# Block with state-space and convolution branches, then a gated feed-forward network

A Trainium2 kernel in Tile, and a series of changes to it. Each change is traced through the code, then its result is given.

The kernel normalises 512 tokens, runs a convolution branch and a state-space branch, mixes them through the `wo` product with a residual, and ends with a gated feed-forward part whose `gu` products are formed from seven half-size products per pair of weight tiles. Most weights stream through the five-slot `raw` ring in the order of `ORDER`, and each operand is split into a high and a low part so that `mm3` can form one product from three matmuls. `residual(t)` and `transposed(t)` turn each 128-token tile of the `wo` result into the `mov` operands, while `prep_a` and `prep_s` prepare the first feed-forward weights. Tile inserts the semaphores and the slot waits; `not_before`, `in_order` and `tc.issue_after` add order edges on top, and `hold` names the instructions behind which weight preparation is held.

## The kernel

This version passes the check below. Parts that the changes do not touch are left out, as marked.

~~~python
from contextlib import ExitStack
import numpy as np
import concourse.bass as bass
import concourse.tile as tile
from concourse import mybir
from concourse._compat import with_exitstack
from concourse.masks import make_identity, make_upper_triangular
F32 = mybir.dt.float32
F32R = mybir.dt.float32r
BF16 = mybir.dt.bfloat16
AF = mybir.ActivationFunctionType
ALU = mybir.AluOpType
PSUM = bass.MemoryType.PSUM
DRAM = bass.MemoryType.DRAM
P = 128
T = 512
NT = T // P
D = 1024
NK = D // P
DI = 2 * D
H = 32
HD = 64
G = 8
HG = H // G
GW = DI // G
KC = 31
KS = 4
FF = 2816
NF = FF // P
RMS_EPS = 1e-6
LN_EPS = 1e-5
OFF_Z = 2 * D
OFF_XBC = OFF_Z + DI
OFF_B = OFF_XBC + DI
OFF_C = OFF_B + G * P
OFF_DT = OFF_C + G * P
OFF_GATE = OFF_DT + H
PRM = [
# ... lines 39 to 51 left out
PRM_OFF = {}
# ... lines 53 to 56 left out
PRM_W = _o
FPG = PRM_OFF["ffn_pre_g"]
RAW_BUFS = 5
W_BUFS = 5
W_AHEAD = 3
NS = 9
EARLY = 4
DT2 = 6
VA_BUFS = 10
WARM = 8
RAW_AHEAD = 3
EARLY_U = 4
DMA_EVERY = 2
DMA_FROM = 8
ADD_LO = (2, 3, 4) + tuple(range(7, FF // P, 2))
GU_AHEAD = 5
MOV_AT = 192
S_AHEAD = 5
TAPS_GLU = 12
TAPS = (6, 14, 18, 20, 20, 20, 20, 20)
TAPS_GATE = 5
ORDER = []
for _j in range(NK):
    ORDER += [("zd", _i) for _i in range(3)] if _j == EARLY else []
    ORDER += [("val", _j), ("glu", _j)]
for _g in range(G):
    _so = [("so", 2 * _g - 6 + _i) for _i in range(4)] if _g % 2 and _g > 1 else []
    ORDER += [("x", 2 * _g), ("x", 2 * _g + 1), ("B", _g)] + _so[:2] + [("C", _g)] + _so[2:]
    ORDER += [("z", 0), ("z", 1)] if _g == 1 else [("zz", 2 * _g - 4 + _i) for _i in range(4)] if _g and _g % 2 == 0 else []
ORDER += [("gs", _i) for _i in range(6)] + [("so", 2 * G - 4 + _i) for _i in range(4)]
ORDER += [("gs", _i) for _i in range(6, NK)] + [("gc", _i) for _i in range(NK)] + [("pw", _i) for _i in range(NK)]
ORDER += [("wo", _i) for _i in range(NK)]
ORDER += [("gu", 2 * _i) for _i in range(EARLY_U)] + [("gu", 2 * _i + 1) for _i in range(EARLY_U)]
ORDER += [("gu", _i) for _i in range(2 * EARLY_U, 2 * NF)]
NS2 = 5
KS2 = 4 * NS2
STEPS = []
for _s in (
    "P0 P1 T0 P2 S0 T1 P3 S1 T2 S2 P4 T3",
    "p0 S3 p1 T4 p2 S4 p3 p4 Q0 Q1 Q2 q0",
    "q1 Q3 q2 Q4 q3 s0 s1 s2 s3",
):
    STEPS += [(_w[0], int(_w[1:])) for _w in _s.split()]
BLOCKS = {"P": ((1, 0),), "T": ((1, 1),), "S": ((1, 2),), "p": ((1, 3),), "Q": ((2, 1), (2, 2))}
for _n, _j in STEPS:
    ORDER += [("wd", _j)] if _n == "k" else [(f"w{_r}", 4 * _j + _b) for _r, _b in BLOCKS.get(_n, ())]
ORDER += [("wd", _i) for _i in range(KS2, NF)]
ZZ_LAST = [("zz", 4 * _p + 3) for _p in range(G // 2 - 1)]
def b3(ap, n):
    return ap.unsqueeze(len(ap.shape)).to_broadcast(list(ap.shape) + [n])
@with_exitstack
def block_kernel(ctx: ExitStack, tc: tile.TileContext, x, xT, x0, prm, hp, gp, w, out):
    nc = tc.nc
    act, dve, pe, pool = nc.scalar, nc.vector, nc.tensor, nc.gpsimd
    cp = ctx.enter_context(tc.tile_pool(name="const", bufs=1))
    wp = ctx.enter_context(tc.tile_pool(name="wts", bufs=1))
    sm = ctx.enter_context(tc.tile_pool(name="small", bufs=1))
    place = ctx.enter_context(tc.tile_pool(name="place", bufs=1))
    place.tile([P, 40], F32, name="place")
    raws, split, more_raw = {}, {}, []
    late = {}
    seq = {key: n for n, key in enumerate(ORDER)}
    GU = range(seq["gu", 0], seq["w1", 0])
    def w_raw(n):
        if n < len(ORDER) and n not in raws and late.get(n, True) is not None:
            if n in late:
                raws[n] = late[n]
            elif more_raw and n >= GU[0] and n % 7 < 2:
                raws[n] = more_raw[0].tile([P, 1024], F32, tag="raw2", bufs=2, name=f"raw{n}")
            else:
                raws[n] = wp.tile([P, 1024], F32, tag="raw", bufs=RAW_BUFS, name=f"raw{n}")
            tc.keep_in_program_order(nc.sync.dma_start(raws[n], w[n]))
    def w_part(n, c):
        (hi, lo), src = split[n], raws[n]
        act.copy(hi[:, c], src[:, c])
        after_zz = n > 5 and ORDER[n - 2] in ZZ_LAST
        if n % DMA_EVERY == DMA_EVERY - 1 and DMA_FROM < n < seq[("gc", 0)] and not after_zz:
            act.activation(lo[:, c], hi[:, c].bitcast(F32), AF.Copy, scale=-1.0)
            mark["lo"] = pool.dma_start(lo[:, c], w[n][:, c].bitcast(F32R), accum_op=ALU.add)
        else:
            mark["wlo"] = dve.tensor_tensor(out=lo[:, c], in0=src[:, c], in1=hi[:, c].bitcast(F32), op=ALU.subtract)
    def w_split(n, pool_=None, tags=None, bufs=2, parts=1):
        if n in split or n >= len(ORDER):
            return
        for r in range(n, n + RAW_AHEAD):
            w_raw(r)
        tags, bufs = (tags, bufs) if tags else (("whi", "wlo"), W_BUFS)
        split[n] = [(pool_ or wp).tile([P, 1024], F32R, tag=tg, bufs=bufs, name=f"{tg}_{n}") for tg in tags]
        if parts == 1:
            w_part(n, slice(0, 1024))
    def w_get(*key, ahead=W_AHEAD):
        n = seq[key]
        for m in range(n, n + ahead + 1):
            w_split(m)
        return split[n]
    mark = {}
    def not_before(ins, first):
        edge = mybir.DependencyInfo(mybir.DependencyClass.NoSync, mybir.DependencyReason.DATA)
        tc.add_manual_dep(ins.ins, first.ins.name, edge, reason="spread")
    def mm3(ps, lh, ll, rh, rl, start, stop, more=False):
        mark["pe"] = pe.matmul(ps, lh, rh, start=start, stop=False, skip_group_check=more)
        pe.matmul(ps, lh, rl, start=False, stop=False, skip_group_check=more)
        mark["pe3"] = pe.matmul(ps, ll, rh, start=False, stop=stop, skip_group_check=more)
        return mark["pe"]
    def power(out_, in_, mul, add, n):
        m = sm.tile([P, n], F32, tag=f"pm{n}", bufs=2, name="pm")
        pool.tensor_scalar(out=m, in0=in_, scalar1=mul, scalar2=add, op0=ALU.mult, op1=ALU.add)
        pool.tensor_tensor(out=out_, in0=m, in1=neg_half[:, :n], op=ALU.pow)
    ident = cp.tile([P, P], F32, name="ident")
    make_identity(nc, ident)
    neg_half = cp.tile([P, 4], F32, name="neg_half")
    pool.memset(neg_half, -0.5)
    prm_t = cp.tile([P, PRM_W], F32, name="prm_t")
    def col(name, i):
        o = PRM_OFF[name] + i
        return prm_t[:, o : o + 1]
    mid = ctx.enter_context(ExitStack())
    mix = ctx.enter_context(ExitStack())
    hp_pool = mix.enter_context(tc.tile_pool(name="hT", bufs=1, side="right"))
    hhi = hp_pool.tile([P, NK, T], F32R, tag="hi", name="hhi")
    hlo = hp_pool.tile([P, NK, T], F32R, tag="lo", name="hlo")
    hp_pool.tile([P, 80], F32, name="hT_place")
    def proj(ps, wt, rhs=None, ks=slice(0, NK)):
        wh, wl = wt
        rhi, rlo = rhs or ([hhi[:, k, :] for k in range(NK)], [hlo[:, k, :] for k in range(NK)])
        for k in range(NK)[ks]:
            c = slice(k * P, (k + 1) * P)
            mm3(ps, wh[:, c], wl[:, c], rhi[k], rlo[k], k == 0, k == NK - 1)
    sp = mid.enter_context(tc.tile_pool(name="mid", bufs=1))
    def va_tile(name):
        return sp.tile([P, T], F32, tag="va", bufs=VA_BUFS, name=name)
    def sg_tile(name):
        return sp.tile([P, T], F32, tag="sg", bufs=5, name=name)
    br = ctx.enter_context(ExitStack())
    ssd = br.enter_context(tc.tile_pool(name="ssd", bufs=1))
    dr = br.enter_context(tc.tile_pool(name="dr", bufs=1, space=DRAM))
    psp = ctx.enter_context(tc.tile_pool(name="banks", bufs=1, space=PSUM))
    turn = {}
    def in_turn(kind, first, n, name):
        i = turn[kind] = turn.get(kind, -1) + 1
        return psp.tile([P, T], F32, tag=f"bank{(first + i % n) % 8}", name=name)
    def yd_tile(n, name):
        return psp.tile([P, T], F32, tag=f"bank{n}", name=name)
    def aux_tile(name):
        return in_turn("aux", 2, 3, name)
    def mm_tile(name):
        return in_turn("mm", 5, 3, name)
    def glu_tile(name):
        return in_turn("glu", 5, 5, name)
    def xbc_tile(name):
        return ssd.tile([P, T], F32, tag="xbc", bufs=7, name=name)
    def flat(a):
        return a.rearrange("p a b -> p (a b)")
    def in_order(ins):
        return tc.keep_in_program_order(ins)
    woken = ssd.tile([P, GW], F32, tag="jk", name="woken")[:, :P]
    dve.memset(woken, 0.0)
    warm = cp.tile([P, 1], F32, name="warm")
# ... lines 215 to 218 left out
    x0g = ssd.tile([P, 3 * GW], F32, tag="yo", name="x0g")
    pre_g = x0g[:, T : T + NK]
    xk = [x0g[:, :T]] + [xbc_tile(f"xT{k}") for k in range(1, NK)]
    ehi = [sp.tile([P, T], F32R, tag=f"so{k}", name=f"ehi{k}") for k in range(NK)]
    eL = [ssd.tile([P, 4, T], F32R, tag="L", bufs=2, name=f"elo{k}") for k in range(2)]
    elo = [eL[k // 4][:, k % 4, :] for k in range(NK)]
    parts = {0: slice(0, 256), 2: slice(256, 512), 4: slice(512, 1024)}
    for n in range(3):
        raws[n] = wp.tile([P, 1024], F32, tag="raw", bufs=RAW_BUFS, name=f"raw{n}")
    def load(c):
        for n in range(3):
            in_order(nc.sync.dma_start(raws[n][:, c], w[n][:, c]))
# ... lines 231 to 238 left out
    hp_t = ssd.tile([P, 3, H], F32, name="hp_t")
    in_order(nc.sync.dma_start(hp_t, hp))
    ones = ssd.tile([P, P], F32, name="ones")
    pool.memset(ones, 1.0)
    ssq = ssd.tile([P, T], F32, tag="xdt", name="ssq")
    def split_x(k):
        e_ = dve.scalar_tensor_tensor(
            out=elo[k], in0=xk[k], scalar=pre_g[:, k : k + 1], in1=ehi[k].bitcast(F32), op0=ALU.mult, op1=ALU.subtract,
        )
        if k in parts:
            not_before(e_, mark["wlo"])
# ... lines 250 to 266 left out
    rb = sp.tile([P, T], F32, tag="rb", name="rb")
    nrm = sm.tile([P, NT], F32, tag="nrm", name="nrm")
    dgs = []
    def norm_x():
        ps = aux_tile("pss")
        for t in range(NT):
            pe.matmul(ps[:, t : t + 1], ssq[:, t * P : (t + 1) * P], ones[:, :1], start=True, stop=True)
        act.copy(nrm, ps[:, :NT])
        power(nrm, nrm, 1.0 / D, RMS_EPS, NT)
        for t in range(NT):
            dgs.append(va_tile(f"dg{t}")[:, :P])
            dve.tensor_scalar(out=dgs[t], in0=ident, scalar1=nrm[:, t : t + 1], scalar2=None, op0=ALU.mult)
    def norm_to_all():
        ps = aux_tile("prb")
        with tc.issue_after(mark["pe"].ins):
            for t in range(NT):
                pe.matmul(ps[:, t * P : (t + 1) * P], ones, dgs[t], start=True, stop=True)
        act.copy(rb, ps)
    def norm_h():
        for k in range(NK):
            hk = va_tile(f"hk{k}")
            dve.scalar_tensor_tensor(out=hk, in0=xk[k], scalar=col("pre_g", k), in1=rb, op0=ALU.mult, op1=ALU.mult)
            act.copy(hhi[:, k, :], hk)
            dve.tensor_tensor(out=hlo[:, k, :], in0=hk, in1=hhi[:, k, :].bitcast(F32), op=ALU.subtract)
    tri = ssd.tile([P, P], F32, name="tri")
    make_upper_triangular(nc, tri, 1.0, diag=True)
    CH = NT * H
    dtt = ssd.tile([P, NT, H], F32, name="dtt")
    nacs = ssd.tile([P, NT, H], F32, name="nacs")
    eacs = ssd.tile([P, NT, H], F32, name="eacs")
    dec = ssd.tile([P, NT, H], F32, name="dec")
    cd = ssd.tile([P, NT, H], F32, name="cd")
    scr = dr.tile([H, NT, P], F32, name="scr")
    scratch = ssd.tile([P, 8, CH], F32, tag="y", bufs=2, name="scratch")
# ... lines 301 to 335 left out
    def by_table(ins):
        if "table" in mark:
            not_before(ins, mark["table"])
        mark["table"] = ins
    def make_L(g, first=None):
        L = ssd.tile([P, HG, NT, P], F32, tag="L", bufs=2, name=f"L{g}")
# ... lines 342 to 357 left out
    def conv_some(n):
        for _ in range(min(n, len(taps))):
            not_before(taps.pop(0)(), mark["pe"])
    def tap(j, d):
        def go():
            if d == 0:
                va.append(va_tile(f"a{j}"))
                return act.activation(
                    va[j], vs[j], AF.Identity, scale=col("dw_w", j * KC + KC - 1), bias=col("dw_b", j)
                )
            return dve.scalar_tensor_tensor(
                out=va[j][:, d:], in0=vs[j][:, : T - d], scalar=col("dw_w", j * KC + KC - 1 - d),
                in1=va[j][:, d:], op0=ALU.mult, op1=ALU.add,
            )
        return go
    st = {}
    def proj_z0():
        z = ssd.tile([P, NT, GW], F32, tag="z", bufs=1, name="z0")
# ... lines 376 to 386 left out
    def gated(j, pv, pg, early):
        v, sg = va_tile(f"v{j}"), sg_tile(f"sg{j}")
        if early:
            dve.tensor_tensor(out=sg, in0=pg, in1=rb, op=ALU.mult)
            act.activation(sg, sg, AF.Sigmoid, bias=col("glu_b", NK + j))
            dve.tensor_tensor(out=v, in0=pv, in1=rb, op=ALU.mult)
            dve.scalar_tensor_tensor(out=v, in0=v, scalar=col("glu_b", j), in1=sg, op0=ALU.add, op1=ALU.mult)
        else:
            act.activation(sg, pg, AF.Sigmoid, bias=col("glu_b", NK + j))
            dve.scalar_tensor_tensor(out=v, in0=pv, scalar=col("glu_b", j), in1=sg, op0=ALU.add, op1=ALU.mult)
        vs.append(v)
        taps.extend([tap(j, d) for d in range(KC)])
    for j in range(NK):
# ... lines 400 to 402 left out
        if j == DT2:
            running_sums()
            L = {0: make_L(0)}
# ... lines 406 to 439 left out
    def conv4(ps, i, name):
        a = xbc_tile(name)
        act.activation(a, ps, AF.Identity, scale=col("ssm_w", i * KS + KS - 1), bias=col("ssm_b", i))
        for d in range(1, KS):
            dve.scalar_tensor_tensor(
                out=a[:, d:], in0=ps[:, : T - d], scalar=col("ssm_w", i * KS + KS - 1 - d),
                in1=a[:, d:], op0=ALU.mult, op1=ALU.add,
            )
        by_table(act.activation(a, a, AF.Silu))
        return a
    def proj_x(g, e):
        ps = mm_tile(f"px{g}_{e}")
        proj(ps, w_get("x", 2 * g + e))
        st.setdefault(g, {})[f"x{e}"] = conv4(ps, 2 * g + e, f"x{g}_{e}")
    def proj_bc(g, n):
        ps = mm_tile(f"p{n}{g}")
        proj(ps, w_get(n, g))
        st[g][n] = conv4(ps, (2 if n == "B" else 3) * G + g, f"{n}{g}")
    def proj_z1():
        z = ssd.tile([P, NT, GW], F32, tag="z", bufs=1, name="z1")
# ... lines 460 to 471 left out
    def proj_zz(g):
        z = ssd.tile([P, NT, GW], F32, tag="z", bufs=1, name=f"z{g}")
# ... lines 474 to 491 left out
    def s1(g):
        s = st[g]
        hs = slice(HG * g, HG * (g + 1))
        xdt = ssd.tile([P, NT, HG, HD], F32, tag="xdt", name=f"xdt{g}")
        y = ssd.tile([P, NT, HG, HD], F32, tag="y", bufs=2, name=f"y{g}")
        xdec = ssd.tile([P, NT - 1, HG, HD], F32, tag="xdec", name=f"xdec{g}")
# ... lines 498 to 514 left out
        BT = ssd.tile([P, NT - 1, P], F32, tag="BT", name=f"BT{g}")
# ... lines 516 to 520 left out
        L = s["L"].rearrange("p h c l -> p h (c l)")
        dve.tensor_tensor(out=L, in0=L, in1=ps.unsqueeze(1).to_broadcast([P, HG, T]), op=ALU.mult)
        s.update(xdt=xdt, y=y, xdec=xdec, BT=BT)
    def s2(g):
        s = st[g]
        hs = slice(HG * g, HG * (g + 1))
        prev = ssd.tile([P, NT - 1, HG, HD], F32, tag="prev", name=f"prev{g}")
        tmp = ssd.tile([P, HG, HD], F32, tag="ptmp", bufs=2, name=f"ptmp{g}")
# ... lines 529 to 545 left out
    def s3(g):
# ... lines 547 to 558 left out
        yo = ssd.tile([P, NT - 1, HG, HD], F32, tag="yo", name=f"yo{g}")
# ... lines 560 to 574 left out
        ss = ssd.tile([P, NT], F32, tag="ss", bufs=2, name=f"ss{g}")
        rs = ssd.tile([P, NT], F32, tag="rs", bufs=2, name=f"rs{g}")
        for c in range(NT):
            jk = ssd.tile([P, GW], F32, tag="jk", name="jk")
# ... lines 579 to 583 left out
    def s4(g):
        s = st[g]
        yz = s["y"].rearrange("p c h d -> p c (h d)")
        if g % 2 == 0:
            ys[g // 2] = [ssd.tile([P, 4, T], F32R, tag=f"y{n}", name=f"y{n}{g}") for n in "hl"]
# ... lines 589 to 612 left out
    so = [sp.tile([P, T], F32, tag=f"so{i}", name=f"so{i}") for i in range(NK)]
# ... lines 614 to 644 left out
    def gate(n, i, out_, taps_=TAPS_GATE):
        ps = mm_tile(f"p{n}{i}")
        proj(ps, w_get(n, i))
        act.activation(out_, ps, AF.Sigmoid, bias=col("gate_b", i + (NK if n == "gs" else 0)))
        gates[n, i] = out_
        conv_some(taps_)
    def mul_s(i):
        dve.tensor_tensor(out=so[i], in0=so[i], in1=gates["gs", i], op=ALU.mult)
# ... lines 653 to 669 left out
    vp = mid.enter_context(tc.tile_pool(name="vT", bufs=1))
    vhi = vp.tile([P, NK, T], F32R, name="vhi")
    vlo = vp.tile([P, NK, T], F32R, name="vlo")
    gc = vp.tile([P, NK, T], F32, name="gc")
    def ln(t):
        tok = slice(t * P, (t + 1) * P)
        st6 = vp.tile([P, 2, 6], F32, tag="st6", bufs=2, name=f"st6{t}")
        mv = vp.tile([P, 2], F32, tag="mv", bufs=2, name=f"mv{t}")
        rs = vp.tile([P, 1], F32, tag="lrs", bufs=2, name=f"lrs{t}")
# ... lines 679 to 685 left out
        for b in range(2):
            xn = vp.tile([P, T], F32, tag="xn", bufs=6, name=f"lxn{t}_{b}")
# ... lines 688 to 691 left out
    def ln_back(t):
        tok = slice(t * P, (t + 1) * P)
        for b in range(2):
            xn = lxn[t, b]
            ps = aux_tile(f"pv{t}_{b}")
            for j in range(4):
                pe.transpose(ps[:, j * P : (j + 1) * P], xn[:, j * P : (j + 1) * P], ident)
            for j in range(4):
                k = 4 * b + j
                act.activation(
                    va[k][:, tok], ps[:, j * P : (j + 1) * P], AF.Silu, scale=col("ln_g", k), bias=col("ln_b", k)
                )
# ... lines 704 to 708 left out
    for i in range(NK):
# ... lines 710 to 714 left out
        if i == 5:
            for k in range(NK):
                act.copy(vhi[:, k, :], va[k])
                dve.tensor_tensor(out=vlo[:, k, :], in0=va[k], in1=vhi[:, k, :].bitcast(F32), op=ALU.subtract)
    mix.close()
    mp = mix.enter_context(tc.tile_pool(name="mp", bufs=1, side="right"))
    M2 = T // 2
    mt = [[mp.tile([P, NK, M2], F32R, tag=f"m{n}{p}", name=f"m{n}{p}") for p in "hl"] for n in range(2)]
    mp.tile([P, 80], F32, name="mp_place")
    wo0 = seq[("wo", 0)]
    for i in range(NK):
        pw = mm_tile(f"ppw{i}")
        proj(pw, w_get("pw", i), ([vhi[:, k, :] for k in range(NK)], [vlo[:, k, :] for k in range(NK)]))
        sg = sg_tile(f"m{i}")
        dve.scalar_tensor_tensor(out=sg, in0=pw, scalar=col("pw_b", i), in1=gc[:, i, :], op0=ALU.add, op1=ALU.mult)
        dve.tensor_tensor(out=sg, in0=sg, in1=so[i], op=ALU.add)
        for n in range(2):
            (mh, ml), s_ = mt[n], sg[:, n * M2 : (n + 1) * M2]
            act.copy(mh[:, i, :], s_)
            dve.tensor_tensor(out=ml[:, i, :], in0=s_, in1=mh[:, i, :].bitcast(F32), op=ALU.subtract)
    mid.close()
    dr2 = ctx.enter_context(tc.tile_pool(name="dr2", bufs=1, space=DRAM))
    x2d = dr2.tile([T, D], F32, name="x2d")
    def bank(name, n=None):
        return in_turn("big", 0, 8, name) if n is None else yd_tile(n, name)
    def tm_tiles(key):
        return [[bank(f"tm_{key}_{t}_{n}") for n in range(2)] for t in range(NT)]
    def tm_step(ps, t, k, nk, ah, al, wt, ns=(0, 1)):
        wh, wl = wt
        for n in ns:
            c = slice(n * T, (n + 1) * T)
            mm3(ps[t][n], ah, al, wh[:, c], wl[:, c], k == 0, k == nk - 1)
    def mean_sq(src, pool_, tag, n):
        ss = sm.tile([P, 1], F32, tag=f"ss{n}", bufs=2, name=f"ss{n}_{tag}")
        jk = pool_.tile([P, T], BF16, tag="jk", bufs=1, name=f"jk{n}_{tag}")
        mark["sq"] = act.activation(jk, src, AF.Square, scale=D**-0.5, accum_out=ss)
        return ss
    def factor(ss, tag):
        rs = sm.tile([P, 1], F32, tag="rs1", bufs=2, name=f"rs_{tag}")
        m = sm.tile([P, 1], F32, tag="pm1", bufs=2, name=f"pm_{tag}")
        mark["pm"] = dve.tensor_scalar(out=m, in0=ss[0], scalar1=ss[1], scalar2=RMS_EPS, op0=ALU.add, op1=ALU.add)
        mark["pow"] = pool.tensor_tensor(out=rs, in0=m, in1=neg_half[:, :1], op=ALU.pow)
        return rs
    def scale_of(srcs, pool_, tag):
        return factor([mean_sq(srcs[n], pool_, tag, n) for n in range(2)], tag)
    cols2 = [slice(0, T), slice(T, D)]
    h2 = ctx.enter_context(ExitStack())
    h2p = h2.enter_context(tc.tile_pool(name="h2", bufs=1))
    HB = T // 2
    KB = NK // 2
    MOV = ("b11", "b21", "b22", "t1", "t2", "t3", "t4")
    mov, at = {}, [0]
    def place_at(pool_, to):
        n = (to - at[0]) % 512
        if n:
            pool_.tile([P, n // 4], F32, tag=f"place{at[0]}", name=f"place{at[0]}")
            at[0] += n
    place_at(h2p, MOV_AT)
    for n in MOV:
        mov[n] = [h2p.tile([P, KB, HB], F32R, tag=f"m_{n}{p}", name=f"{n}{p}") for p in "hl"]
    w2 = h2.enter_context(tc.tile_pool(name="w2", bufs=1))
    place_at(w2, 0)
    pm = ExitStack()
    pmp = pm.enter_context(tc.tile_pool(name="pm", bufs=2, side="right"))
    pb = ExitStack()
    pbp = pb.enter_context(tc.tile_pool(name="pb", bufs=2))
    gpost0 = pbp.tile([P, D], F32, bufs=1, name="gpost0")
# ... lines 782 to 784 left out
    def pair_of_tiles():
        i = n_alloc[0]
        n_alloc[0] += 1
        pool_, tags = (wp, ("whi", "wlo")) if i % 8 in (0, 1, 2, 6, 7) else (w2, ("chi", "clo"))
        return [pool_.tile([P, 1024], F32R, tag=tg, bufs=W_BUFS if pool_ is wp else 3, name=f"{tg}_g{i}") for tg in tags]
    def g_raw(u, i):
        n = seq[("gu", 2 * u + i)]
        for r in range(n, min(n + (GU_AHEAD if more_raw else RAW_AHEAD), GU[-1] + 1)):
            w_raw(r)
        return raws[n]
    def halve(names, u, src, room, again=None):
        hi, lo = room
        a_ = act.copy(hi, src)
        if again is not None:
            d_ = act.activation(lo, hi.bitcast(F32), AF.Copy, scale=-1.0)
            pool.dma_start(lo, again.bitcast(F32R), accum_op=ALU.add)
        else:
            d_ = dve.tensor_tensor(out=lo, in0=src, in1=hi.bitcast(F32), op=ALU.subtract)
        if hold:
            not_before(a_, hold[0])
            not_before(d_, hold[again is None])
        for i, n in enumerate(names):
            c = slice(i * T, (i + 1) * T)
            forms[u, n] = hi[:, c], lo[:, c]
    def prep_a(u, room=None):
        if u < NF and (u, "a11") not in forms:
            again = w[seq[("gu", 2 * u)]] if u in ADD_LO else None
            halve(("a11", "a12"), u, g_raw(u, 0), room or pair_of_tiles(), again)
    s1s = {}
    def load_s1(u):
        if u == 1:
            s1s[u] = w2.tile([P, T], F32, tag="s1", bufs=2, name=f"s1_{u}")
        else:
            s1s[u] = mp.tile([P, T], F32, tag="m1l", name=f"s1_{u}")
        nc.sync.dma_start(s1s[u], w[seq["gu", 2 * u + 1]][:, :T])
    def add_s1(u):
        return pool.dma_start(s1s[u], w[seq["gu", 2 * u + 1]][:, T:], accum_op=ALU.add)
    def add_s3(u):
        return pool.dma_start(g_raw(u, 1)[:, :T], w[seq["gu", 2 * u]][:, :T], accum_op=ALU.add)
    def prep_s(u):
        if u >= NF or (u, "s1") in forms:
            return
        ra, rb_ = g_raw(u, 0), g_raw(u, 1)
        (a11, a12), (a21, a22) = [(r[:, :T], r[:, T:]) for r in (ra, rb_)]
        if u in s1s:
            s1_ = s1s[u]
        else:
            s1_ = w2.tile([P, T], F32, tag="s1", bufs=2, name=f"s1_{u}")
            sum_ = dve.tensor_tensor(out=s1_, in0=a21, in1=a22, op=ALU.add)
            if u == 3:
                not_before(sum_, mark["t4"][1])
            dve.tensor_tensor(out=a21, in0=a11, in1=a21, op=ALU.add)
        sum_ = dve.tensor_tensor(out=a11, in0=s1_, in1=a11, op=ALU.add)
        if hold:
            not_before(sum_, hold[1])
        dve.tensor_tensor(out=a12, in0=a11, in1=a12, op=ALU.add)
        def s1_halves():
            halve(("s1",), u, s1_, [w2.tile([P, T], F32R, tag=tg, bufs=2, name=f"{tg}_{u}") for tg in ("dhi", "dlo")])
        def halves():
            halve(("s2", "s4"), u, ra, pair_of_tiles())
            if u != 1:
                s1_halves()
            if u == 0:
                hold[1] = mark["dg"]
            halve(("s3", "a22"), u, rb_, pair_of_tiles())
        if u == 1:
            s1_halves()
        if u > 1:
            halves()
        return halves
    def product(ps, u, wn, mn, start):
        wh, wl = forms[u, wn]
        mh, ml = mov[mn]
        last = mark["pe3"]
        for k in range(KB):
            c = slice(k * P, (k + 1) * P)
            m = mm3(ps, wh[:, c], wl[:, c], mh[:, k], ml[:, k], start and k == 0, k == KB - 1, not start)
            if k == 0 and mark.get("chain"):
                not_before(m, last)
    b12_raw = [seq["gu", 2 * u + 1] for u in (1, 2)]
    late.update({n: None for n in b12_raw})
    xrs, xgs = {}, {}
    def residual(t, ps):
        nonlocal hold
        xr = pbp.tile([P, D], F32, tag="xr", name=f"xr{t}")
        nc.scalar.dma_start(xr, x[t * P : (t + 1) * P, :])
        mg = pbp.tile([P, D], F32, tag="mg", bufs=1, name=f"mg{t}")
        ss = []
        for n, c in enumerate(cols2):
            ss.append(mean_sq(ps[n], pbp, f"a{t}", n))
            if t:
                not_before(mark["sq"], mark["xg" if t > 1 else "xs"])
            dve.tensor_tensor(out=mg[:, c], in0=ps[n], in1=gpost0[:, c], op=ALU.mult)
        first_sq = mark["sq"]
        rs = factor(ss, f"a{t}")
        ss = []
        for n, c in enumerate(cols2):
            m = dve.scalar_tensor_tensor(out=xr[:, c], in0=mg[:, c], scalar=rs, in1=xr[:, c], op0=ALU.mult, op1=ALU.add)
            ss.append(mean_sq(xr[:, c], pbp, f"b{t}", n))
        if t == 3:
            hold += [first_sq, m]
        rs = factor(ss, f"b{t}")
        if t < 2:
            xs = [w2.tile([P, T], F32, tag=tg, bufs=2, name=f"xs{t}_{tg}") for tg in ("dhi", "dlo")]
            for n, c in enumerate(cols2):
                mark["xs"] = act.activation(xs[n], xr[:, c], AF.Copy, scale=rs)
            xrs[t] = xs
        else:
            dg = pbp.tile([P, P], F32, tag="dg", name=f"dg{t}")
            mark["dg"] = dve.tensor_scalar(out=dg, in0=ident, scalar1=rs, scalar2=None, op0=ALU.mult)
            xrs[t] = [xr[:, c] for c in cols2]
            dgs[t:] = [dg]
        nc.scalar.dma_start(x2d[t * P : (t + 1) * P, :], xr)
    def transposed(t):
        tok = slice((t // 2) * P, (t // 2 + 1) * P)
        xg = []
        for n in range(2):
            pt = bank(f"ptr{t}_{n}", 2 * (t == 1) + n).rearrange("p (k q) -> p k q", k=KB)
            for k in range(KB):
                src = xrs[t][n][:, k * P : (k + 1) * P]
                if t < 2:
                    m = pe.transpose(pt[:, k, :], src, ident)
                else:
                    m = pe.matmul(pt[:, k, :], src, dgs[t], start=True, stop=True)
                if t >= 2:
                    not_before(m, mark["pe3"])
                    mark["pe3"] = m
            tg = dict(tag=f"xg{t}{n}", bufs=1) if t % 2 == 0 else dict(tag=f"xg{n}", bufs=1)
            xg.append(pmp.tile([P, KB, P], F32, name=f"xg{t}_{n}", **tg))
            if n == 0:
                dve.tensor_tensor(
                    out=xg[n], in0=pt, in1=b3(prm_t[:, FPG + KB * n : FPG + KB * n + KB], P), op=ALU.mult
                )
            else:
                for k in range(KB):
                    mark["xg"] = act.activation(
                        xg[n][:, k], pt[:, k], AF.Copy, scale=prm_t[:, FPG + KB + k : FPG + KB + k + 1]
                    )
        def halved(name, src, sign=1.0):
            hi, lo = [m[:, :, tok] for m in mov[name]]
            if sign > 0:
                h_ = act.copy(hi, src)
                l_ = dve.tensor_tensor(out=lo, in0=src, in1=hi.bitcast(F32), op=ALU.subtract)
            else:
                h_ = act.activation(hi, src, AF.Copy, scale=-1.0)
                l_ = dve.scalar_tensor_tensor(
                    out=lo, in0=src, scalar=-1.0, in1=hi.bitcast(F32), op0=ALU.mult, op1=ALU.subtract
                )
            if name == "b22":
                not_before(h_, mark["hi"])
                not_before(l_, mark["lo"])
            mark["hi"], mark["lo"] = mark[name] = h_, l_
        if t % 2 == 0:
            halved("b11", xg[0])
            halved("b21", xg[1])
            xgs[t] = xg
            return
        b11, b21 = xgs[t - 1]
        t1, t2 = [pmp.tile([P, KB, P], F32, tag=f"t{i}", bufs=1, name=f"t{i}_{t}") for i in (1, 2)]
        def sums():
            dve.tensor_tensor(out=t1, in0=b11, in1=xg[0], op=ALU.subtract)
            dve.tensor_tensor(out=t2, in0=t1, in1=xg[1], op=ALU.add)
            halved("t1", t1)
            halved("t2", t2, -1.0)
        def rest():
            halved("b22", xg[1])
            dve.tensor_tensor(out=t1, in0=xg[1], in1=xg[0], op=ALU.subtract)
            halved("t3", t1)
            dve.tensor_tensor(out=t2, in0=t2, in1=b21, op=ALU.subtract)
            halved("t4", t2)
        return sums, rest
    for k in range(2, NK):
        w_split(wo0 + k, *((wp, ("whi", "wlo")) if k > 5 else (w2, ("chi", "clo"))), W_BUFS if k > 5 else 3)
    ps = tm_tiles("wo")
    steps = [(t, k) for k in range(4) for t in (0, 1)] + [(t, k) for t in (0, 1) for k in range(4, NK)]
    steps += [(t, k) for t in (2, 3) for k in range(NK)]
    for t, k in steps:
        (mh, ml), tok = mt[t // 2], slice(t % 2 * P, (t % 2 + 1) * P)
        tm_step(ps, t, k, NK, mh[:, k, tok], ml[:, k, tok], split[wo0 + k])
        if k == NK - 1:
            residual(t, ps[t])
            if t == 2:
                others()
        if (t, k) == (2, 1):
            transposed(0)
            first_room = [mp.tile([P, 2, 1024], F32R, tag=f"m0{p}", name=f"a01{p}") for p in "hl"]
            for u in range(2):
                prep_a(u, [m[:, u] for m in first_room])
        if (t, k) == (2, 5):
            with tc.issue_after(mark["pe"].ins):
                sums, others = transposed(1)
            sums()
        if (t, k) in ((3, 1), (3, 2)):
            prep_a(k + 1)
        if (t, k) == (3, 2):
            load_s1(1)
        if (t, k) == (3, 6):
            not_before(add_s1(1), mark["pow"])
        if (t, k) == (3, 4):
            halves = prep_s(0)
        if (t, k) == (3, 5):
            with tc.issue_after(mark["pe"].ins):
                transposed(2)
    sg = {}
    c1, c2 = slice(0, HB), slice(HB, T)
    def add(to, ps):
        return dve.tensor_tensor(out=to, in0=ps, in1=to, op=ALU.add)
    D_ = {}
    def begin(u):
        f, e = u // 2, u % 2
        if u == 1:
            d1 = h2e.tile([P, T], F32, tag="d1", bufs=1, name="d1")
            D_[u] = [d1, None]
        elif e == 0:
            sg[f] = D_[u] = [h2e.tile([P, T], F32, tag=f"sg{i}", bufs=2, name=f"sg{f}_{i}") for i in range(2)]
        else:
            D_[u] = [f32[:, 2 * f + i, :] for i in range(2)]
        act.copy(D_[u][0][:, c1], X[u])
        add(D_[u][0][:, c1], Y[u])
        return D_[u]
    X, Y, V = {}, {}, {}
    def first(u):
        xy = bank(f"xy{u}", 2 + u if u < EARLY_U else None)
        yv = xy if u < EARLY_U else bank(f"yv{u}")
        X[u], Y[u] = xy[:, :HB], yv[:, HB:]
        V[u] = yv[:, :HB]
        product(X[u], u, "a11", "b11", True)
        product(Y[u], u, "a12", "b21", u >= EARLY_U)
    room = mp.tile([P, 2, 1024], F32, tag="m1h", name="b12")
    for i, n in enumerate(b12_raw):
        late[n] = room[:, i]
        w_raw(n)
    load_s1(2)
    halves()
    mark["chain"] = True
    for u in range(3):
        first(u)
        if u == 0:
            hold[1] = mark["pm"]
            halves = prep_s(1)
    for u in (1, 2):
        not_before(add_s3(u), mark["pow"])
    add_s1(2)
    sums, rest = transposed(3)
    pb.close()
    h2e = h2.enter_context(tc.tile_pool(name="h2e", bufs=2))
    more_raw.append(h2e)
    sums()
    begin(0)
    rest()
    begin(1)
    hold[:] = mark["t3"]
    halves()
    hold[:] = mark["t4"]
    first(3)
    turn["big"] = 1 + EARLY_U
    prep_s(2)
    hold.clear()
    pm.close()
    mix.close()
    fp = ctx.enter_context(tc.tile_pool(name="f", bufs=1, side="right"))
    f32 = fp.tile([P, NF, T], F32, name="f32")
    def f_out(u, i):
        return f32[:, u - 1 + i, :] if u % 2 else D_[u][i]
    def x2(u):
        if u not in D_:
            begin(u)
        product(X[u], u, "s2", "t2", False)
        act.copy(D_[u][0][:, c2], X[u])
    def v1(u):
        if u < EARLY_U:
            V[u] = bank(f"v{u}")[:, :HB]
        product(V[u], u, "s1", "t1", True)
        if u == 1:
            D_[u][1] = f32[:, 1, :]
        act.copy((D_[u][1] if u in D_ else begin(u)[1])[:, c2], V[u])
    def x3(u):
        f, e = u // 2, u % 2
        d, to = D_[u][1][:, c2], f_out(u, 1)[:, c2]
        product(X[u], u, "s3", "t3", False)
        add(d, X[u])
        if e == 0:
            act.activation(d, d, AF.Silu, scale=-1.0)
        else:
            gated_by(to, d, sg[f][1][:, c2])
    def v2(u):
        f, e = u // 2, u % 2
        d = D_[u][0]
        product(V[u], u, "s4", "b22", False)
        add(d[:, c2], V[u])
        if e == 0:
            act.activation(d, d, AF.Silu)
        else:
            dve.tensor_tensor(out=f_out(u, 0), in0=d, in1=sg[f][0], op=ALU.mult)
    def x4(u):
        f, e = u // 2, u % 2
        d = D_[u][1][:, c1]
        product(X[u], u, "a22", "t4", False)
        if e == 0:
            act.activation(d, X[u], AF.Silu, scale=-1.0)
        else:
            gated_by(f_out(u, 1)[:, c1], X[u], sg[f][1][:, c1])
    def gated_by(out_, src, by):
        dve.scalar_tensor_tensor(out=out_, in0=src, scalar=-1.0, in1=by, op0=ALU.mult, op1=ALU.mult)
    start = {0: "v0 x0 v1 w0 y0", 1: "x1 w1 z0 y1", 2: "x2 v2 z1 y2", 3: "x3 v3 z2 w2 y3"}
    step = {"v": v1, "x": x2, "w": v2, "y": x3, "z": x4}
    F_, Wd, keep = {}, {}, {}
    one, two = [f32[:, e : KS2 : 2, :] for e in range(2)]
    def f_of(j, of, c):
        return of[:, 2 * j : 2 * j + 2, c]
    def slot(tag, shape, name, dtype=F32):
        return h2p.tile(shape, dtype, tag=f"m_{tag}", name=name)
    ROOMS = ("s1", "sg", "b11h", "b11l", "b21h", "b21l", "t2l", "t3l")
    KEEP = ("t2h", "t1h", "t1l", "t3h", "t4h")
    n_room = [0]
    def f_room(name):
        r = ROOMS[n_room[0] % len(ROOMS)]
        n_room[0] += 1
        if r == "s1":
            return [w2.tile([P, 2, HB], F32R, tag="s1", bufs=2, name=f"f{p}_{name}") for p in "hl"]
        if r == "sg":
            return [h2e.tile([P, 2, HB], F32R, tag=f"sg{i}", bufs=2, name=f"f{p}_{name}") for i, p in enumerate("hl")]
        t = slot(r, [P, 2, 2, HB], f"f_{name}", F32R)
        return [t[:, 0], t[:, 1]]
    def f_form(key, src):
        hi, lo = F_[key] = f_room(f"{key[0]}{key[1]}")
        act.copy(hi, src)
        dve.tensor_tensor(out=lo, in0=src, in1=hi.bitcast(F32), op=ALU.subtract)
    def w_form(key, src, again=None):
        hi, lo = Wd[key] = pair_of_tiles()
        act.copy(hi, src)
        if again is not None:
            act.activation(lo, hi.bitcast(F32), AF.Copy, scale=-1.0)
            pool.dma_start(lo, w[again].bitcast(F32R), accum_op=ALU.add)
        else:
            dve.tensor_tensor(out=lo, in0=src, in1=hi.bitcast(F32), op=ALU.subtract)
    def w_of(r, j, b):
        n = seq[f"w{r}", 4 * j + b]
        for m in range(n, min(n + RAW_AHEAD, len(ORDER))):
            w_raw(m)
        return raws[n]
    def prep(key):
# ... lines 1127 to 1138 left out
        elif kind == "T":
            t3 = w2.tile([P, 2, HB], F32, tag="dhi" if j % 2 else "dlo", bufs=2, name=f"t3_{j}")
# ... lines 1141 to 1194 left out
    pt = ctx.enter_context(tc.tile_pool(name="pt", bufs=1))
# ... lines 1196 to 1198 left out
    def quad(key, ps, start, stop, more=False, es=(0, 1)):
        (wh, wl), (fh, fl) = Wd[key], F_[key]
        for i in range(2):
            c = slice(i * T, (i + 1) * T)
            for e in es:
                tok = slice(e * P, (e + 1) * P)
                before = mark["pe3"]
                m = mm3(ps[e], fh[:, i, tok], fl[:, i, tok], wh[:, c], wl[:, c], start and i == 0, stop and i == 1, more)
                not_before(m, before)
    A, C, B, D_2 = [[bank(f"tm_{n}{e}") for e in range(2)] for n in "acbd"]
    def f_step(t, k, n):
        (wh, wl), c, before = Wd["k", k], slice(n * T, (n + 1) * T), mark["pe3"]
        fh, fl = [f[:, t % 2, t // 2 * P : (t // 2 + 1) * P] for f in F_["k", k]]
        m = mm3(ps[t][n], fh, fl, wh[:, c], wl[:, c], False, k == NF - 1, True)
        not_before(m, before)
# ... lines 1214 to 1260 left out
    for t, tg in zip((1, 3, 0, 2), KEEP):
        xres[t] = slot(tg, [P, D], f"xres{t}")
        tc.keep_in_program_order(nc.sync.dma_start(xres[t], x2d[t * P : (t + 1) * P, :]))
    def store(t, mg, rs):
        for n, c in enumerate(cols2):
            dve.scalar_tensor_tensor(
                out=xres[t][:, c], in0=mg[n], scalar=rs, in1=xres[t][:, c], op0=ALU.mult, op1=ALU.add
            )
            (nc.sync if n == 0 else nc.scalar).dma_start(out[t * P : (t + 1) * P, c], xres[t][:, c])
    done = None
    for t in (1, 3, 0, 2):
        mg = [w2.tile([P, T], F32, tag=tg, bufs=2, name=f"mg_{tg}{t}") for tg in ("dhi", "dlo")]
# ... lines 1273 to 1285 left out
def _feature_major(wt, cols):
    return wt[:, cols].reshape(NK, P, -1).transpose(1, 0, 2).reshape(P, -1)
# ... lines 1288 to 1322 left out
    def cols(v):
        return v.reshape(-1, P).T
# ... lines 1325 to 1343 left out
def kernel(**inputs):
# ... lines 1345 to 1348 left out
    for name, a in _layout({k: np.asarray(v) for k, v in inputs.items()}).items():
        a = np.ascontiguousarray(a)
        arrays[f"in_{name}"] = a
        args.append(nc.dram_tensor(f"in_{name}", a.shape, mybir.dt.from_np(a.dtype), kind="ExternalInput").ap())
    o = nc.dram_tensor("out_0", (T, D), F32, kind="ExternalOutput").ap()
# ... lines 1354 to 1358 left out
~~~

## The check

Each version is built for the chip and then run in the instruction-level simulator with its race detector on. The run must end, and the outputs must be finite and agree with the reference within bounds. A version can fail by a data race (a PSUM bank conflict among them), a semaphore race, a deadlock, NaN or inf, wrong values, a read of memory that it has not written, or a refusal by the build. The simulator fills memory that was never written with NaN and refuses most reads of bytes that still belong to an earlier tile. Tile gives a tile its slot at its first write; tiles of one tag take their slots in the order in which the code first writes them, while other ready work may be reordered; a deadlock over slots is found when the kernel is built.

## Change 1, to the kernel above

~~~diff
--- before.py
+++ after.py
@@ -1066,7 +1066,7 @@
         if e == 0:
             act.activation(d, d, AF.Silu, scale=-1.0)
         else:
-            gated_by(to, d, sg[f][1][:, c2])
+            gated_by(d, d, sg[f][1][:, c2])
     def v2(u):
         f, e = u // 2, u % 2
         d = D_[u][0]
@@ -1075,7 +1075,7 @@
         if e == 0:
             act.activation(d, d, AF.Silu)
         else:
-            dve.tensor_tensor(out=f_out(u, 0), in0=d, in1=sg[f][0], op=ALU.mult)
+            dve.tensor_tensor(out=d, in0=d, in1=sg[f][0], op=ALU.mult)
     def x4(u):
         f, e = u // 2, u % 2
         d = D_[u][1][:, c1]
@@ -1083,7 +1083,7 @@
         if e == 0:
             act.activation(d, X[u], AF.Silu, scale=-1.0)
         else:
-            gated_by(f_out(u, 1)[:, c1], X[u], sg[f][1][:, c1])
+            gated_by(d, X[u], sg[f][1][:, c1])
     def gated_by(out_, src, by):
         dve.scalar_tensor_tensor(out=out_, in0=src, scalar=-1.0, in1=by, op0=ALU.mult, op1=ALU.mult)
     start = {0: "v0 x0 v1 w0 y0", 1: "x1 w1 z0 y1", 2: "x2 v2 z1 y2", 3: "x3 v3 z2 w2 y3"}
~~~

The gating steps in `x3`, `v2` and `x4` now write their results into `D_[u]` instead of into the slice that `f_out` names. Two things are to be checked: whether the in-place write in `v2` leaves every odd `u`, `u == 1` with its `d1` included, with its result in `f32[:, u - 1, :]`, and whether `D_[u][1]` is `f32[:, u, :]` whenever `x3` and `x4` gate an odd `u`.

`v2` takes `d = D_[u][0]`. For odd `u` from 3 up, `begin` sets `D_[u] = [f32[:, 2 * f + i, :] for i in range(2)]` with `2 * f` equal to `u - 1`, so `d` is the slice that `f_out(u, 0)` names. For `u == 1` it sets `D_[u] = [d1, None]`, and `d1` is a tile of `h2e`. With `out=d` the product of `v2(1)` stays in `d1`. `D_[1][1]` is slice 1, `D_[3]` holds slices 2 and 3, and even `u` use `sg` tiles, so slice 0 of `f32` loses its writer.

At the second place, `v1(1)` executes `D_[u][1] = f32[:, 1, :]`. In `start` it stands in string 0, ahead of `y1` and `z1`, so `x3` and `x4` still store to the same slice.

`one` is `f32[:, 0:20:2, :]`, and `f_of(0, one, c)` covers slices 0 and 2. `f32` lies on the right side, over bytes last used by `mp` and by the `xg` tiles of `pm`. Slice 0 is read without having been written, over bytes of an earlier `xg` tile.

Verdict: it reads memory that it has not written, or goes out of bounds.

Result: the version read memory that it had not written, or went out of bounds.

~~~text
RuntimeError: Attempt to read data for sbuf tensor f32_6395 (id: 781) accessed memory that's potentially conflicting with
  - xg3_0_6300 (line 913, id: 762)
~~~

## Change 2, to the kernel above

~~~diff
--- before.py
+++ after.py
@@ -872,40 +872,28 @@
         ss = []
         for n, c in enumerate(cols2):
             ss.append(mean_sq(ps[n], pbp, f"a{t}", n))
-            if t:
-                not_before(mark["sq"], mark["xg" if t > 1 else "xs"])
-            dve.tensor_tensor(out=mg[:, c], in0=ps[n], in1=gpost0[:, c], op=ALU.mult)
-        first_sq = mark["sq"]
+            m = dve.tensor_tensor(out=mg[:, c], in0=ps[n], in1=gpost0[:, c], op=ALU.mult)
+        if t == 3:
+            hold += [mark["sq"], m]
         rs = factor(ss, f"a{t}")
         ss = []
         for n, c in enumerate(cols2):
-            m = dve.scalar_tensor_tensor(out=xr[:, c], in0=mg[:, c], scalar=rs, in1=xr[:, c], op0=ALU.mult, op1=ALU.add)
+            dve.scalar_tensor_tensor(out=xr[:, c], in0=mg[:, c], scalar=rs, in1=xr[:, c], op0=ALU.mult, op1=ALU.add)
             ss.append(mean_sq(xr[:, c], pbp, f"b{t}", n))
-        if t == 3:
-            hold += [first_sq, m]
         rs = factor(ss, f"b{t}")
-        if t < 2:
-            xs = [w2.tile([P, T], F32, tag=tg, bufs=2, name=f"xs{t}_{tg}") for tg in ("dhi", "dlo")]
-            for n, c in enumerate(cols2):
-                mark["xs"] = act.activation(xs[n], xr[:, c], AF.Copy, scale=rs)
-            xrs[t] = xs
-        else:
-            dg = pbp.tile([P, P], F32, tag="dg", name=f"dg{t}")
-            mark["dg"] = dve.tensor_scalar(out=dg, in0=ident, scalar1=rs, scalar2=None, op0=ALU.mult)
-            xrs[t] = [xr[:, c] for c in cols2]
-            dgs[t:] = [dg]
+        dg = pbp.tile([P, P], F32, tag="dg", name=f"dg{t}")
+        mark["dg"] = dve.tensor_scalar(out=dg, in0=ident, scalar1=rs, scalar2=None, op0=ALU.mult)
+        xrs[t] = xr, dg
         nc.scalar.dma_start(x2d[t * P : (t + 1) * P, :], xr)
     def transposed(t):
         tok = slice((t // 2) * P, (t // 2 + 1) * P)
+        xr, dg = xrs[t]
         xg = []
         for n in range(2):
             pt = bank(f"ptr{t}_{n}", 2 * (t == 1) + n).rearrange("p (k q) -> p k q", k=KB)
             for k in range(KB):
-                src = xrs[t][n][:, k * P : (k + 1) * P]
-                if t < 2:
-                    m = pe.transpose(pt[:, k, :], src, ident)
-                else:
-                    m = pe.matmul(pt[:, k, :], src, dgs[t], start=True, stop=True)
+                c = slice((KB * n + k) * P, (KB * n + k + 1) * P)
+                m = pe.matmul(pt[:, k, :], xr[:, c], dg, start=True, stop=True)
                 if t >= 2:
                     not_before(m, mark["pe3"])
                     mark["pe3"] = m
~~~

Every token tile's scaling now goes through a `dg` matmul in `transposed`, the `xs` copies and the order edges on `mean_sq` go, and `hold` takes an earlier vector instruction. Two things are to be checked: whether the two `xr` and two `dg` slots are released by `transposed(t)` before `residual(t + 2)` must write them, and whether the new `hold` pair and the unpinned `mean_sq` calls leave an order without a slot deadlock.

`xr` and `dg` have two slots each. The residuals run at steps (0,7), (1,7), (2,7) and (3,7); `transposed(0)` runs at (2,1) and `transposed(1)` at (2,5). The last readers of the first `xr` are its `mean_sq` calls, the `x2d` store and eight matmuls of `transposed(0)`, which also read `dg`. Those matmuls wait for banks 0 and 1, which `residual(0)` frees. Tile 1 does the same with banks 2 and 3 before `residual(3)`. A matmul computes `lhsT.T @ rhs` (the Trainium skill, "TensorE: Matmul & The Clock Gate"), so a diagonal `dg` transposes `xr` and scales each token by `rs`.

`jk` has one slot, so the `mean_sq` calls keep code order. Each second pair waits for a `factor` of the pair just before it, so every wait points backwards. At `t == 3`, `hold` gets the second `mean_sq` on the scalar engine and the second `mg` product on the vector engine. Both precede `halves()`, as does `mark["dg"]`, which every `residual` now sets. No edge or slot closes a circle.

Verdict: it passes the check.

Result: the version passed the check.

## Change 3, to the kernel above

~~~diff
--- before.py
+++ after.py
@@ -114,14 +114,11 @@
     place = ctx.enter_context(tc.tile_pool(name="place", bufs=1))
     place.tile([P, 40], F32, name="place")
     raws, split, more_raw = {}, {}, []
-    late = {}
     seq = {key: n for n, key in enumerate(ORDER)}
     GU = range(seq["gu", 0], seq["w1", 0])
     def w_raw(n):
-        if n < len(ORDER) and n not in raws and late.get(n, True) is not None:
-            if n in late:
-                raws[n] = late[n]
-            elif more_raw and n >= GU[0] and n % 7 < 2:
+        if n < len(ORDER) and n not in raws:
+            if more_raw and n >= GU[0] and n % 7 < 2:
                 raws[n] = more_raw[0].tile([P, 1024], F32, tag="raw2", bufs=2, name=f"raw{n}")
             else:
                 raws[n] = wp.tile([P, 1024], F32, tag="raw", bufs=RAW_BUFS, name=f"raw{n}")
@@ -812,15 +809,10 @@
             halve(("a11", "a12"), u, g_raw(u, 0), room or pair_of_tiles(), again)
     s1s = {}
     def load_s1(u):
-        if u == 1:
-            s1s[u] = w2.tile([P, T], F32, tag="s1", bufs=2, name=f"s1_{u}")
-        else:
-            s1s[u] = mp.tile([P, T], F32, tag="m1l", name=f"s1_{u}")
+        s1s[u] = w2.tile([P, T], F32, tag="s1", bufs=2, name=f"s1_{u}")
         nc.sync.dma_start(s1s[u], w[seq["gu", 2 * u + 1]][:, :T])
     def add_s1(u):
         return pool.dma_start(s1s[u], w[seq["gu", 2 * u + 1]][:, T:], accum_op=ALU.add)
-    def add_s3(u):
-        return pool.dma_start(g_raw(u, 1)[:, :T], w[seq["gu", 2 * u]][:, :T], accum_op=ALU.add)
     def prep_s(u):
         if u >= NF or (u, "s1") in forms:
             return
@@ -831,7 +823,7 @@
         else:
             s1_ = w2.tile([P, T], F32, tag="s1", bufs=2, name=f"s1_{u}")
             sum_ = dve.tensor_tensor(out=s1_, in0=a21, in1=a22, op=ALU.add)
-            if u == 3:
+            if u > 1:
                 not_before(sum_, mark["t4"][1])
             dve.tensor_tensor(out=a21, in0=a11, in1=a21, op=ALU.add)
         sum_ = dve.tensor_tensor(out=a11, in0=s1_, in1=a11, op=ALU.add)
@@ -846,6 +838,8 @@
                 s1_halves()
             if u == 0:
                 hold[1] = mark["dg"]
+            if u == 1:
+                not_before(dve.tensor_tensor(out=a21, in0=a11, in1=a22, op=ALU.subtract), hold[1])
             halve(("s3", "a22"), u, rb_, pair_of_tiles())
         if u == 1:
             s1_halves()
@@ -861,8 +855,6 @@
             m = mm3(ps, wh[:, c], wl[:, c], mh[:, k], ml[:, k], start and k == 0, k == KB - 1, not start)
             if k == 0 and mark.get("chain"):
                 not_before(m, last)
-    b12_raw = [seq["gu", 2 * u + 1] for u in (1, 2)]
-    late.update({n: None for n in b12_raw})
     xrs, xgs = {}, {}
     def residual(t, ps):
         nonlocal hold
@@ -872,7 +864,7 @@
         ss = []
         for n, c in enumerate(cols2):
             ss.append(mean_sq(ps[n], pbp, f"a{t}", n))
-            if t:
+            if t and t < 3:
                 not_before(mark["sq"], mark["xg" if t > 1 else "xs"])
             dve.tensor_tensor(out=mg[:, c], in0=ps[n], in1=gpost0[:, c], op=ALU.mult)
         first_sq = mark["sq"]
@@ -911,8 +903,8 @@
                     mark["pe3"] = m
             tg = dict(tag=f"xg{t}{n}", bufs=1) if t % 2 == 0 else dict(tag=f"xg{n}", bufs=1)
             xg.append(pmp.tile([P, KB, P], F32, name=f"xg{t}_{n}", **tg))
-            if n == 0:
-                dve.tensor_tensor(
+            if n == 0 or t == 2:
+                mark["xg"] = dve.tensor_tensor(
                     out=xg[n], in0=pt, in1=b3(prm_t[:, FPG + KB * n : FPG + KB * n + KB], P), op=ALU.mult
                 )
             else:
@@ -964,6 +956,7 @@
         if k == NK - 1:
             residual(t, ps[t])
             if t == 2:
+                sums()
                 others()
         if (t, k) == (2, 1):
             transposed(0)
@@ -973,7 +966,6 @@
         if (t, k) == (2, 5):
             with tc.issue_after(mark["pe"].ins):
                 sums, others = transposed(1)
-            sums()
         if (t, k) in ((3, 1), (3, 2)):
             prep_a(k + 1)
         if (t, k) == (3, 2):
@@ -1010,11 +1002,6 @@
         V[u] = yv[:, :HB]
         product(X[u], u, "a11", "b11", True)
         product(Y[u], u, "a12", "b21", u >= EARLY_U)
-    room = mp.tile([P, 2, 1024], F32, tag="m1h", name="b12")
-    for i, n in enumerate(b12_raw):
-        late[n] = room[:, i]
-        w_raw(n)
-    load_s1(2)
     halves()
     mark["chain"] = True
     for u in range(3):
@@ -1022,9 +1009,6 @@
         if u == 0:
             hold[1] = mark["pm"]
             halves = prep_s(1)
-    for u in (1, 2):
-        not_before(add_s3(u), mark["pow"])
-    add_s1(2)
     sums, rest = transposed(3)
     pb.close()
     h2e = h2.enter_context(tc.tile_pool(name="h2e", bufs=2))
~~~

The `late` buffers and `add_s3` go, second-half weights use the ordinary `raw` ring, `s3` of `u == 1` becomes a subtraction, and `sums()` moves after `residual(2)`. Two things are to be checked: whether `a11` minus `a22` in `halves` equals the sum `add_s3` formed, and whether `raw` and `s1` slots come free without waiting on work that needs the tiles queued for them.

In `prep_s(1)`, `s1s[1]` holds a21 + a22, from `load_s1(1)` and `add_s1(1)`. The line `sum_ = dve.tensor_tensor(out=a11, in0=s1_, in1=a11, op=ALU.add)` makes `a11` the sum a11 + a21 + a22. `halves` subtracts the unchanged `a22` from it and leaves a11 + a21 in `a21`. `add_s3` accumulated a11 onto a21, which is the same value up to rounding.

The five `raw` slots hold `("gu", 0)`, 2, 4, 6 and 1, and the loads of 3 and 5 queue behind them. `halves()` of `u == 0` reads only 0 and 1, and its `hold` edges lead to `residual(3)`, whose matmuls use `wo` weights. It frees two slots for 3 and 5; `halves` of `u == 1` then reads 2 and 3 and frees both. `s1` has two slots, for `u` 1 and 0; `load_s1(1)` is a plain `nc.sync.dma_start`, not kept in order with the `w_raw` loads, so it need not wait behind the load of 3. Their last readers are the `s1_halves` copies, whose `dhi` and `dlo` slots the transposes of `xs` free, so `prep_s(2)` gets one.

`sums()` still writes `t2` before `others()` reads it.

Verdict: it passes the check.

Result: the version passed the check.

## Change 4, on top of change 3

~~~diff
--- before.py
+++ after.py
@@ -740,7 +740,9 @@
         wh, wl = wt
         for n in ns:
             c = slice(n * T, (n + 1) * T)
-            mm3(ps[t][n], ah, al, wh[:, c], wl[:, c], k == 0, k == nk - 1)
+            before = mark["pe3"]
+            m = mm3(ps[t][n], ah, al, wh[:, c], wl[:, c], k == 0, k == nk - 1)
+            not_before(m, before)
     def mean_sq(src, pool_, tag, n):
         ss = sm.tile([P, 1], F32, tag=f"ss{n}", bufs=2, name=f"ss{n}_{tag}")
         jk = pool_.tile([P, T], BF16, tag="jk", bufs=1, name=f"jk{n}_{tag}")
@@ -898,9 +900,8 @@
                     m = pe.transpose(pt[:, k, :], src, ident)
                 else:
                     m = pe.matmul(pt[:, k, :], src, dgs[t], start=True, stop=True)
-                if t >= 2:
-                    not_before(m, mark["pe3"])
-                    mark["pe3"] = m
+                not_before(m, mark["pe3"])
+                mark["pe3"] = m
             tg = dict(tag=f"xg{t}{n}", bufs=1) if t % 2 == 0 else dict(tag=f"xg{n}", bufs=1)
             xg.append(pmp.tile([P, KB, P], F32, name=f"xg{t}_{n}", **tg))
             if n == 0 or t == 2:
~~~

Each matmul triple in `tm_step`, and every transpose in `transposed`, now gets an order edge to the instruction last stored in `mark["pe3"]`. Two things are to be checked: whether every such edge points to an instruction traced earlier, so that the edges and `issue_after` form no cycle, and whether the `ptr` bank waits inside that fixed order depend only on matmuls placed before them.

`tm_step` reads `before = mark["pe3"]` ahead of its own `mm3`, so the edge goes to the last matmul of the preceding triple, or to the last transpose. For step (0,0) that is the last triple of the `pw` projection. In `transposed`, `not_before(m, mark["pe3"])` is followed by `mark["pe3"] = m`, so each transpose points to the one before it. `issue_after` adds edges to `mark["pe"]`, a matmul of the step just traced. Every edge runs from a later to an earlier instruction, and such edges form no cycle.

`transposed(0)` stands after step (2,1). Its banks 0 and 1 are freed by `residual(0)`, which needs the matmuls up to (0,7). `transposed(1)` stands after (2,5) and takes banks 2 and 3 from `residual(1)`, which needs those up to (1,7). `transposed(2)` stands after (3,5): banks 0 and 1 are free once tile 0's `xg` is written, and `residual(2)` needs matmuls up to (2,7) and `mark["xg"]` of `transposed(1)`. `transposed(3)` follows `residual(3)`. Each wait ends through matmuls already placed.

Verdict: it passes the check.

Result: the version passed the check.

## Change 5, on top of change 4

~~~diff
--- before.py
+++ after.py
@@ -68,7 +68,7 @@
 EARLY_U = 4
 DMA_EVERY = 2
 DMA_FROM = 8
-ADD_LO = (2, 3, 4) + tuple(range(7, FF // P, 2))
+ADD_LO = (2, 3) + tuple(range(7, FF // P, 2))
 GU_AHEAD = 5
 MOV_AT = 192
 S_AHEAD = 5
@@ -740,9 +740,7 @@
         wh, wl = wt
         for n in ns:
             c = slice(n * T, (n + 1) * T)
-            before = mark["pe3"]
-            m = mm3(ps[t][n], ah, al, wh[:, c], wl[:, c], k == 0, k == nk - 1)
-            not_before(m, before)
+            mm3(ps[t][n], ah, al, wh[:, c], wl[:, c], k == 0, k == nk - 1)
     def mean_sq(src, pool_, tag, n):
         ss = sm.tile([P, 1], F32, tag=f"ss{n}", bufs=2, name=f"ss{n}_{tag}")
         jk = pool_.tile([P, T], BF16, tag="jk", bufs=1, name=f"jk{n}_{tag}")
@@ -968,7 +966,9 @@
             with tc.issue_after(mark["pe"].ins):
                 sums, others = transposed(1)
         if (t, k) in ((3, 1), (3, 2)):
+            hold[:] = 2 * [mark["xg"]]
             prep_a(k + 1)
+            hold.clear()
         if (t, k) == (3, 2):
             load_s1(1)
         if (t, k) == (3, 6):
~~~

`ADD_LO` loses 4, `tm_step` loses its order edges, and `prep_a(2)` and `prep_a(3)` run with `hold` temporarily set to `mark["xg"]`. Two things are to be checked: whether `mark["xg"]` can complete without any slot or engine turn that the held copies must first give up, and whether `hold` contains exactly the pair from `residual(3)` when `halves` next indexes it.

At steps (3,1) and (3,2) the last assignment to `mark["xg"]` is the fourth `act.activation` of `transposed(1)`. It reads bank 3, which `residual(1)` frees, after transposes that read `xs` of tile 1 and have edges only to one another and to matmuls up to (2,5). Its output has tag `xg1`, whose single slot is unused until then. The held copies read the raws of `("gu", 4)` and `("gu", 6)` and write weight pairs, none of which that chain uses. Both `u` are in `ADD_LO`, so both held instructions run on the scalar engine, behind an instruction traced earlier.

`hold[:] = 2 * [mark["xg"]]` gives two entries, and `hold.clear()` follows each `prep_a`. At (3,4), `prep_s(0)` finds `hold` empty. `residual(3)` appends `[first_sq, m]`, so `halves()` indexes exactly that pair.

Without 4 in `ADD_LO`, `halve` forms `src` minus `hi` on the vector engine, the value that adding `w` to minus `hi` gives. In `tm_step`, the triples of one bank stay ordered by their writes to the same `ps[t][n]`.

Verdict: it passes the check.

Result: the version passed the check.

## Change 6, on top of change 3

~~~diff
--- before.py
+++ after.py
@@ -1050,7 +1050,7 @@
         if e == 0:
             act.activation(d, d, AF.Silu, scale=-1.0)
         else:
-            gated_by(to, d, sg[f][1][:, c2])
+            gated_by(d, d, sg[f][1][:, c2])
     def v2(u):
         f, e = u // 2, u % 2
         d = D_[u][0]
@@ -1059,7 +1059,7 @@
         if e == 0:
             act.activation(d, d, AF.Silu)
         else:
-            dve.tensor_tensor(out=f_out(u, 0), in0=d, in1=sg[f][0], op=ALU.mult)
+            dve.tensor_tensor(out=d, in0=d, in1=sg[f][0], op=ALU.mult)
     def x4(u):
         f, e = u // 2, u % 2
         d = D_[u][1][:, c1]
@@ -1067,7 +1067,7 @@
         if e == 0:
             act.activation(d, X[u], AF.Silu, scale=-1.0)
         else:
-            gated_by(f_out(u, 1)[:, c1], X[u], sg[f][1][:, c1])
+            gated_by(d, X[u], sg[f][1][:, c1])
     def gated_by(out_, src, by):
         dve.scalar_tensor_tensor(out=out_, in0=src, scalar=-1.0, in1=by, op0=ALU.mult, op1=ALU.mult)
     start = {0: "v0 x0 v1 w0 y0", 1: "x1 w1 z0 y1", 2: "x2 v2 z1 y2", 3: "x3 v3 z2 w2 y3"}
~~~

The products in `x3`, `v2` and `x4` for odd `u` are now stored in `D_[u]` rather than where `f_out` points. Two things are to be checked: whether `D_[u][1]` already refers to `f32[:, u, :]` when `x3` and `x4` store to it, and whether every slice `f32[:, u - 1, :]`, that of `u == 1` included, is written before `one` and `two` are read.

In `begin`, an odd `u` from 3 up gets `D_[u] = [f32[:, 2 * f + i, :] for i in range(2)]`, whose second entry is `f32[:, u, :]`. For `u == 1` the second entry starts as `None`, and `v1(1)` sets `D_[u][1] = f32[:, 1, :]`. The strings of `start` place `v1` in entry 0, `y1` in entry 1 and `z1` in entry 2. `x3` and `x4` therefore store where `f_out(u, 1)` pointed.

The first entry decides slice `u - 1`. From 3 up it is `f32[:, u - 1, :]`, so `out=d` in `v2` fills slices 2, 4 and so on. For `u == 1` it is `d1`, a tile of `h2e`. In the version it starts from, `v2(1)` moved the product from `d1` to `f32[:, 0, :]` through `f_out(1, 0)`; now the product remains in `d1` and slice 0 is never filled.

`one` is `f32[:, 0:20:2, :]`, so its first pair in `f_of` takes slice 0. Those bytes on the right side were used earlier by the closed pools `mp` and `pm`, the second of which held the `xg` tiles. The read meets memory of `f32` that was not written.

Verdict: it reads memory that it has not written, or goes out of bounds.

Result: the version read memory that it had not written, or went out of bounds.

~~~text
RuntimeError: Attempt to read data for sbuf tensor f32_6392 (id: 782) accessed memory that's potentially conflicting with
  - xg3_0_6291 (line 905, id: 761)
~~~

## Change 7, on top of change 4

~~~diff
--- before.py
+++ after.py
@@ -900,8 +900,11 @@
                     m = pe.transpose(pt[:, k, :], src, ident)
                 else:
                     m = pe.matmul(pt[:, k, :], src, dgs[t], start=True, stop=True)
-                not_before(m, mark["pe3"])
-                mark["pe3"] = m
+                if t == 3:
+                    not_before(m, mark["pe3"])
+                    mark["pe3"] = m
+                else:
+                    in_order(m)
             tg = dict(tag=f"xg{t}{n}", bufs=1) if t % 2 == 0 else dict(tag=f"xg{n}", bufs=1)
             xg.append(pmp.tile([P, KB, P], F32, name=f"xg{t}_{n}", **tg))
             if n == 0 or t == 2:
@@ -968,7 +971,9 @@
             with tc.issue_after(mark["pe"].ins):
                 sums, others = transposed(1)
         if (t, k) in ((3, 1), (3, 2)):
+            hold[:] = 2 * [mark["xg"]]
             prep_a(k + 1)
+            hold.clear()
         if (t, k) == (3, 2):
             load_s1(1)
         if (t, k) == (3, 6):
~~~

Transposes of tiles 0 to 2 move from `mark["pe3"]` edges to `in_order`, and `prep_a(2)` and `prep_a(3)` run with `hold` set to `mark["xg"]`. Two things are to be checked: whether the transposes now kept in order never wait for a `raw` slot whose release needs those transposes, and whether holding the `prep_a` copies behind `mark["xg"]` leaves `hold` and the slot order right for `residual(3)`.

The traced order is the load of `("gu", 2)`, the transposes of tile 0, the loads of `("gu", 4)` and `("gu", 6)`, tile 1, the loads of 1, 3 and 5, then tile 2. Loads up to 1 reuse `raw` slots that splits of `wo` weights free. The loads of 3 and 5 need two of the slots of 0, 2, 4, 6 and 1. `halves()` of `u == 0` frees those of 0 and 1 after `residual(3)`. The matmuls of tile 3 have edges to `mark["pe3"]`, which tile 2's transposes no longer set, and for `t == 3` no `mean_sq` is tied to `mark["xg"]`. That release therefore needs nothing of tile 2's transposes.

At (3,1) and (3,2), `mark["xg"]` is the last `act.activation` of `transposed(1)`, which uses bank 3 and `xs` of tile 1 and none of the pairs that `prep_a` fills. `hold.clear()` leaves the list empty, so `residual(3)` makes it exactly `[first_sq, m]`. Its `xr` slot comes from tile 1, freed by the `xs` copies and the store, and not by the held copies.

Verdict: it passes the check.

Result: the version passed the check.

## Change 8, on top of change 3

~~~diff
--- before.py
+++ after.py
@@ -909,9 +909,7 @@
                 )
             else:
                 for k in range(KB):
-                    mark["xg"] = act.activation(
-                        xg[n][:, k], pt[:, k], AF.Copy, scale=prm_t[:, FPG + KB + k : FPG + KB + k + 1]
-                    )
+                    act.activation(xg[n][:, k], pt[:, k], AF.Copy, scale=prm_t[:, FPG + KB + k : FPG + KB + k + 1])
         def halved(name, src, sign=1.0):
             hi, lo = [m[:, :, tok] for m in mov[name]]
             if sign > 0:
@@ -956,7 +954,6 @@
         if k == NK - 1:
             residual(t, ps[t])
             if t == 2:
-                sums()
                 others()
         if (t, k) == (2, 1):
             transposed(0)
~~~

The scalar-engine copies in `transposed` no longer update `mark["xg"]`, and the `sums()` call before `others()` after `residual(2)` is removed. Two things are to be checked: whether the `mark["xg"]` that `residual(2)` uses still names an instruction giving a workable order, and whether `t2` of `transposed(1)` and its token columns of `mov["t1"]` and `mov["t2"]` are written before they are read.

In `transposed(1)` the branch `if n == 0 or t == 2` still assigns `mark["xg"]`, to the vector instruction that writes `xg[0]`. `residual(2)` is traced after it, so its `not_before` edge points to an earlier instruction that depends on `ptr` bank 2, `xs` of tile 1 and, through `issue_after`, a matmul of step (2,5). That order works.

`t2` of `transposed(1)` has one first writer, `dve.tensor_tensor(out=t2, in0=t1, in1=xg[1], op=ALU.add)` in `sums`. The pair `sums, others` is bound at step (2,5), and after `residual(2)` only `others()` is called. The later `sums()` follows `sums, rest = transposed(3)` and is the function of tile 3. `others()` writes `t1` afresh, but then executes `dve.tensor_tensor(out=t2, in0=t2, in1=b21, op=ALU.subtract)`, which reads a `t2` that nothing has written.

Token columns 0 to 127 of `mov["t1"]` and `mov["t2"]` also stay unwritten. Their products come later: they need tile 3's `t1` and `t2`, which wait for the single slots that `others()` uses. The read of `t2` is met first, on bytes of an earlier tile.

Verdict: it reads memory that it has not written, or goes out of bounds.

Result: the version read memory that it had not written, or went out of bounds.

~~~text
RuntimeError: Attempt to read data for sbuf tensor t2_1_6014 (id: 710) accessed memory that's potentially conflicting with
  - yl6_4462 (line 585, id: 505)
~~~
